# A change to a kernel

A Trainium2 kernel in raw Bass. Each change is traced through the code before it is run; then its result is given, and at the end why.

## The inputs

From the reference program:

~~~python
D_MODEL = 1024
BATCH = 1
SEQ = 512
DEPTH = 2
HEAD_DIM = 64
MLA_HEADS = 8
MLA_NOPE = 64
MLA_ROPE = 32
MLA_V = 64
MLA_Q_LORA = 384
MLA_KV_LORA = 256
ROPE_THETA = 10000.0
SWA_HEADS = 8
SWA_KV_HEADS = 2
SWA_WINDOW = 128
REL_BUCKETS = 32
REL_MAX_DIST = 128
FOX_HEADS = 16
D_FF = 4 * D_MODEL
D_PLE = 256
BLOCK_Q = 128
DN_ALPHA = (2 * DEPTH) ** 0.25
DN_BETA = (8 * DEPTH) ** -0.25
NORM_EPS = 1e-5
NEG_INF = -1e30
N_EVEN = (DEPTH + 1) // 2
N_ODD = DEPTH // 2
EVEN_SPLIT = (MLA_Q_LORA, MLA_KV_LORA, MLA_ROPE, SWA_HEADS * HEAD_DIM,
              SWA_KV_HEADS * HEAD_DIM, SWA_KV_HEADS * HEAD_DIM)
EVEN_IN = MLA_Q_LORA + MLA_KV_LORA + MLA_ROPE + (SWA_HEADS + 2 * SWA_KV_HEADS) * HEAD_DIM
EVEN_MIX = MLA_HEADS * MLA_V + SWA_HEADS * HEAD_DIM
ODD_SPLIT = (FOX_HEADS * HEAD_DIM, FOX_HEADS * HEAD_DIM, FOX_HEADS * HEAD_DIM, FOX_HEADS)
ODD_IN = 3 * FOX_HEADS * HEAD_DIM + FOX_HEADS
ODD_MIX = FOX_HEADS * HEAD_DIM
DEPTH_2 = 1
GLA_HEADS = 4
GLA_DK = 64
def setup_inputs(seed=0):
    out = dict(first_inputs(seed))
    for name, value in second_inputs(seed + 1).items():
        if name != "x":
            out[name + "_2"] = value
    return out
def setup_inputs(seed=0):
    import zlib
    import numpy as np
    out = dict(_drawn_inputs(seed))
    spreads = {}
    factors = {'ev_q_norm': 8.0,
     'ev_kv_norm': 8.0,
     'ev_sinks': 32.602,
     'ple_b_gate': 7.487,
     'b_gate_2': 8.0,
     'gla_norm_g_2': 7.882,
     'norm2_g_2': 4.797,
     'norm_f_g_2': 22.575,
     'rel_bias': 3.003}
    for name, (base, spread) in spreads.items():
        noise = np.random.default_rng([zlib.crc32(name.encode()), seed]).standard_normal(out[name].shape)
        drawn = base * np.exp(spread * noise) if base else spread * noise
        out[name] = __import__('jax').numpy.asarray(drawn.astype(out[name].dtype))
    for name, factor in factors.items():
        out[name] = (out[name] * factor).astype(out[name].dtype)
    return out
~~~

## The kernel

This version passes the check below. Parts that the changes do not touch are left out, as marked.

~~~python
from contextlib import ExitStack
import numpy as np
import concourse.bass as bass
from concourse import mybir
F32 = mybir.dt.float32
F32R = mybir.dt.float32r
ALU = mybir.AluOpType
ACT = mybir.ActivationFunctionType
P = 128
S = 512
T = S // P
D = 1024
KD = D // P
# ... lines 14 to 21 left out
HD = 64
MLA_H, SWA_H, FOX_H = 8, 8, 16
ROPE = 32
MLA_SCALE = (HD + ROPE) ** -0.5
Q_LORA, KV_LORA = 384, 256
# ... lines 27 to 34 left out
STAGES = [("cq", 4), ("ckv", 4), ("qs", 4), ("kn", 1), ("uq", 3), ("vm", 1), ("out0", 8),
# ... lines 36 to 38 left out
FIRST, CHUNKS = {}, 0
for _name, _n in STAGES:
    FIRST[_name] = CHUNKS
# ... lines 42 to 50 left out
LATENTS = (3, 4, 0, 1, 2)
# ... lines 52 to 55 left out
def kind_of(h):
    return "mla" if h < MLA_H else "swa" if h < FOX0 else "fox"
def block_order(kind):
    return WINDOW_ORDER if kind == "swa" else CAUSAL_ORDER
def item_slot(h):
    return h % 2 if h < MLA_H else h // 2 % 2
def prob_slots(h):
    return 3 if h < FOX0 else 4
def staged_count(h):
    if h < MLA_H:
        return h
    pair = (h - MLA_H) // 2
    if h < FOX0:
        return MLA_H + 1 + (0, 2, 3, 4)[pair]
    return MLA_H + 5 + 2 * ((h - FOX0) // 2 + 1)
# ... lines 71 to 76 stand in the diff
def out_tile(h):
    return h // 2 if h < FOX0 else (h - FOX0) // 2
class Order:
    def __init__(self, engine, sem):
        self.engine, self.sem, self.n, self.extra = engine, sem, 0, 0
    def __call__(self, instruction):
        self.n += 1
        instruction.then_inc(self.sem, 1)
        self.engine.wait_ge(self.sem, self.n + self.extra)
    def mark(self, instruction):
        self.n += 1
        instruction.then_inc(self.sem, 1)
    def settled(self):
        self.engine.wait_ge(self.sem, self.n + self.extra)
# ... lines 91 to 93 left out
def over_chunks(engine, a, b, body):
# ... lines 95 to 99 left out
    elif n:
# ... lines 101 to 104 left out
def program(nc, d, out):
    ctx = ExitStack()
    with ctx:
        def sb(name, shape, dt=F32, at=ctx):
            return at.enter_context(nc.sbuf_tensor(name, shape, dt))
        def sem(name):
            return ctx.enter_context(nc.semaphore(name))
# ... lines 112 to 117 left out
        IDENT = sb("IDENT", [P, P])
# ... lines 119 to 135 left out
        PS = ctx.enter_context(nc.psum_tensor("PS", [P, 8, S], F32))
        PSF = PS[:, :, :].rearrange("p b n -> p (b n)")
# ... lines 138 to 143 left out
        ROT = sb("ROT", [P, 4, S], at=prepare)
        CQ = sb("CQ", [P, T, Q_LORA + KV_LORA], at=prepare)
# ... lines 146 to 170 left out
        PTH = sb("PTH", [P, 2, 1280], F32R, at=attend)
        PTL = sb("PTL", [P, 2, 1280], F32R, at=attend)
        first = ExitStack()
        PB1 = sb("PB1", [P, 3, 1280], at=first)
        QM = sb("QM", [P, MLA_H, S], at=first)
        KMH = sb("KMH", [P, MLA_H, S], F32R, at=first)
        VM = sb("VM", [P, T, 512], at=first)
        QS = sb("QS", [P, T, S], at=first)
        KS = sb("KS", [P, S], at=first)
        VS = sb("VS", [P, T, P], at=first)
# ... lines 181 to 281 left out
        chunk_used = sem("chunk_used")
        const_landed = sem("const_landed")
        xs_landed = [sem(f"first_input_landed{j}") for j in range(4)]
        x_landed = sem("residual_landed")
        vec_landed = sem("vec_landed")
        gate_landed = sem("gate_landed")
        bias_out = sem("bias_out")
        bias_stored = sem("bias_stored")
        bias_landed = sem("bias_landed")
        idle_made = sem("idle_made")
        consts_made = sem("consts_made")
        xt_hi = sem("xt_hi")
        xt_ready = sem("xt_ready")
        yt_copied = sem("yt_copied")
# ... lines 296 to 301 stand in the diff
        lat_turned = sem("latent_turned")
        lat_hi = sem("latent_hi")
        lat_lo = sem("latent_lo")
        k_rotated = sem("k_rotated")
        k_turned_hi = sem("k_rotated_hi")
        k_turned_lo = sem("k_rotated_lo")
        keys_lo = sem("keys_lo")
        queries_out = sem("queries_out")
        values_out = sem("values_out")
        queries_summed = sem("queries_summed")
        late_rotated = sem("late_rotated")
        plain_out = sem("plain_out")
        first_staged = sem("first_staged")
# ... lines 315 to 317 left out
        masked = sem("masked")
# ... lines 319 to 325 left out
        pt_hi = sem("probs_hi")
        pt_lo = sem("probs_lo")
# ... lines 328 to 383 left out
        ve_own = sem("ve_own")
        pool_own = sem("pool_own")
        block = ctx.enter_context(nc.Block())
        BOUND = [(True, "layer", 0), (True, "layer", 1), (False, None, None), (True, "layer", 2),
# ... lines 388 to 390 left out
        def _(sp):
# ... lines 392 to 401 left out
            def load_row(h):
                if h == FOX0:
                    sp.wait_ge(rows_stored, 16)
                if h >= FOX0 + 2:
                    sp.wait_ge(masked, 4 * (h - 1))
# ... lines 407 to 420 left out
        def _(pool):
            own = Order(pool, pool_own)
            def cut(i, j):
                pool.wait_ge(landed[j % RAW], 16 * (j // RAW + 1) + 16 * i)
                if j >= WS:
                    pool.wait_ge(chunk_used, j - WS + 1 + RAW * i)
# ... lines 427 to 454 left out
            for half, (here, done) in enumerate(((half_landed, half_lo), (landed[0], lo_split))):
# ... lines 456 to 467 left out
            pool.wait_ge(plain_out, 4)
            pool.wait_ge(first_staged, 1)
            stage_mla(1)
            pool.wait_ge(plain_out, 5)
# ... lines 472 to 476 left out
            for s in range(15):
                h = s + 3
                if h < MLA_H:
                    pool.wait_ge(scored, 4 * (h - 1))
                    if h == 4:
                        pool.wait_ge(evac, E_FIRST)
# ... lines 483 to 485 left out
                elif h % 2 == 0 and h < FOX0:
                    pool.wait_ge(scored, 28 if h == MLA_H else 4 * (h - 2))
                    if h < MLA_H + 4:
                        stage_pair(h // 2 % 2, QS[:, (h - MLA_H) // 2, :], KS[:, :])
                    else:
                        stage_queries(h // 2 % 2, QS[:, (h - MLA_H) // 2, :])
                normalise(s + 1)
                p = (s + 1) // 2
                if s % 2 and p < 6:
                    if p >= 2:
                        pool.wait_ge(o_ready, 2 * p - 2)
                    stage_values(p % 2, VM[:, :, p * P:(p + 1) * P] if p < 4 else VS[:, :, :])
            c = FIRST["fox"] + 16
            over_chunks(pool, FIRST["out0"] + WS - 1, c + 3, cut)
            pool.wait_ge(evac, E_FOX - 3)
# ... lines 501 to 508 left out
            pool.wait_ge(evac, E_FOX - 1)
# ... lines 510 to 526 left out
        def _(pe):
            def mm(o, a, b, start, stop):
                return pe.matmul(o, a, b, start=start, stop=stop)
            def occupy(bank, n):
                for _ in range(n):
                    mm(PS[:, bank, :].rearrange("p (t n) -> p t n", t=T), IDLE[:, :],
                       IDLE[:, :].unsqueeze(1).to_broadcast([P, T, P]), True, True)
# ... lines 534 to 540 left out
            def features(c, bank, r=0, new=0, freed=None, late=None, steps=None):
                columns, k_tiles = (0, P, 2 * P, 3 * P), KD
                for k in range(k_tiles):
# ... lines 544 to 548 left out
                    for m, col in enumerate(columns):
# ... lines 550 to 556 left out
                    if k % 2:
                        x.then_inc(chunk_used, 1)
# ... lines 559 to 561 left out
            def tokens(c, bank, h=XTH, l=XTL, k_tiles=KD, new=0, steps=None, freed=None):
                for k in range(k_tiles):
# ... lines 564 to 575 left out
                    if k % 2:
                        x.then_inc(chunk_used, 1)
# ... lines 578 to 580 left out
            def wide(c, r, h, l, first, order=(0, 1, 2, 3), late=None):
# ... lines 582 to 586 left out
                x.then_inc(chunk_used, 1)
            def wide_tile(t, c, h, l, first, last):
                ts = slice(t * P, (t + 1) * P)
                for n in range(2):
                    w = slice(UNIT * n, UNIT * (n + 1))
                    x = mm3(PS[:, 2 * t + n, :], h[:, ts], l[:, ts],
                            WH[:, c % WS, w], WL[:, c % WS, w], first, last)
                return x
            def wide_end(c, a, b, parts_ready=None):
# ... lines 596 to 600 left out
                for t in range(T):
# ... lines 602 to 616 left out
                    x.then_inc(*((tile_done, 1) if t < T - 1 else (chunk_used, 2)))
# ... lines 618 to 622 left out
            def qk(h):
# ... lines 624 to 629 left out
                if h:
                    pe.wait_ge(masked, 4 * h)
                a = 0 if kind == "mla" else HD * (h % 2)
                rows = slice(a, a + (96 if kind == "mla" else HD))
                for step, (i, _) in enumerate(block_order(kind)):
# ... lines 635 to 639 left out
                    if kind == "mla":
                        kh, kl = KMH[rows, h, 0:n], key_lo(h)[rows, 0, 0:n]
                    else:
                        kh, kl = AKH[rows, s, k0:k0 + n], AKL[rows, s, k0:k0 + n]
                    x = mm3(o, AQH[rows, s, q], AQL[rows, s, q], kh, kl, True, kind != "fox")
                    if kind != "fox":
                        x.then_inc(scored, 1)
                    elif step % 2:
                        for j, _ in CAUSAL_ORDER[step - 1:step + 1]:
                            bank, col = CAUSAL_S[j]
                            diagonal = slice(col + j * P, col + (j + 1) * P)
                            x = mm(PS[:, bank, diagonal], IDENT_R[:, :], TRI_R[:, :], False, True)
                            x.then_inc(scored, 1)
            def turn(h):
                window = kind_of(h) == "swa"
# ... lines 655 to 667 stand in the diff
            def pv(h):
                window = kind_of(h) == "swa"
                s, v, bank = h % 2, h // 2 % 2, 6 + h % 2
                pe.wait_ge(pt_lo, h + 1)
                pe.wait_ge(vstaged, vstaged_count(h))
                if h >= 2:
                    pe.wait_ge(o_lo, h - 1)
                if window:
                    for kb in (0, 2, 1, 3):
                        n = min(2, T - kb) * P
                        p = slice(WINDOW_T[kb], WINDOW_T[kb] + n)
                        x = mm3(PS[:, bank, kb * P:kb * P + n], AVH[:, v, kb, :], AVL[:, v, kb, :],
                                PTH[:, s, p], PTL[:, s, p], kb == 0, kb == 3)
                else:
                    for kb in range(T):
                        n = S - kb * P
                        p = slice(CAUSAL_T[kb], CAUSAL_T[kb] + n)
                        x = mm3(PS[:, bank, kb * P:S], AVH[:, v, kb, :], AVL[:, v, kb, :],
                                PTH[:, s, p], PTL[:, s, p], kb == 0, kb == 3)
                x.then_inc(o_ready, 1)
            def attend(first):
                last = first + 15
                if first == 0:
                    occupy(3, 8)
                for h in range(first, last + 1):
                    if h + 2 <= last:
                        qk(h + 2)
                    if h == FOX0:
                        pe.wait_ge(evac, E_FOX)
                    elif h == 0:
                        pe.wait_ge(plain_out, 6)
                        pe.wait_ge(late_rotated, 1)
                    if h == first + 1:
                        if first == 0:
                            pe.wait_ge(plain_out, 7)
                            pe.wait_ge(evac, 5)
                        occupy(7, 5)
# ... lines 705 to 707 left out
                pv(last)
            def boundary(b, embed=None):
                add, kind, n = BOUND[b]
                if kind and not add:
                    pe.wait_ge(emb_z, 16)
                    occupy(4, 8)
                for t in range(T):
                    if kind and add and t >= 2:
                        if kind == "rms":
                            pe.wait_ge(var_ready, 4 * n + t + 1)
                            occupy(2 * t, 8 if t == 2 else 2)
                        elif not embed or t == 2:
                            pe.wait_ge(yt_copied, 5 * b + 1)
                            occupy(0, 7 if t == 2 else 2)
                    elif kind and not add and t:
                        pe.wait_ge(var_ready, 4 * n + t + 1)
                        occupy((2 * t + 4) % 8, 5)
                    if kind and t < T - 1:
                        pe.wait_ge(centred, 3 * n + t + 1)
                    elif kind:
# ... lines 728 to 730 left out
                    if not add and t == 0:
                        pe.wait_ge(emb_z, 16 if kind else 8)
                    src = YN[:, t, :] if kind == "rms" else X[:, t, :]
                    for k in range(KD):
                        o = turned_at(b, t) + P * k
                        x = pe.transpose(PSF[:, o:o + P], src[:, k * P:(k + 1) * P], IDENT[:, :])
# ... lines 737 to 746 left out
                else:
                    pe.wait_ge(yt_copied, 5 * b + 2)
                    occupy(0 if add else 4, 9)
# ... lines 750 to 778 left out
            def embed_tile(c, layer, half, t):
# ... lines 780 to 791 left out
                if t == T - 1:
                    pe.wait_ge(emb_tile, 8 * layer + 4 * half + 4)
                    pe.sem_inc(chunk_used, 1)
            def gate_half(c, new=0, freed=None):
# ... lines 796 to 800 left out
                for k in range(KD - 2):
# ... lines 802 to 809 left out
                    if k % 2:
                        x.then_inc(chunk_used, 1)
# ... lines 812 to 814 left out
                for t in range(T):
                    one(KD - 2, t)
                    x = one(KD - 1, t)
                    x.then_inc(*((gate_summed, 1) if t < T - 1 else (chunk_used, 1)))
# ... lines 819 to 823 left out
            def biases(n):
                pe.wait_ge(evac, 1)
                pe.wait_ge(const_landed, CONST_ALL)
                pe.wait_ge(consts_made, 1)
                if n:
                    pe.wait_ge(bias_out, n)
# ... lines 830 to 835 left out
            occupy(1, 18)
            c = FIRST["cq"]
            def opening(k, a, b, first):
                u = UNIT * (k % 2)
                for t in range(T):
                    ts = slice(t * P, (t + 1) * P)
                    mm(PS[:, 4 + t, 0:Q_LORA], a[:, k, ts], b[:, k // 2, u:u + Q_LORA], first, False)
                w = slice(u + Q_LORA, u + UNIT)
                return mm(PS[:, 0, :], b[:, k // 2, w], a[:, k, :], first, False)
            for ks in ((0,), (1,), (2, 3)):
# ... lines 846 to 858 left out
                if k % 2:
                    x.then_inc(chunk_used, 1)
            for k in range(4, KD):
# ... lines 862 to 865 left out
                for t in range(T):
                    ts = slice(t * P, (t + 1) * P)
                    mm3(PS[:, 4 + t, 0:Q_LORA], XTH[:, k, ts], XTL[:, k, ts],
                        WH[:, cc % WS, u:u + Q_LORA], WL[:, cc % WS, u:u + Q_LORA], k == 0, k == KD - 1)
                w = slice(u + Q_LORA, u + UNIT)
                x = mm3(PS[:, 0, :], WH[:, cc % WS, w], WL[:, cc % WS, w], XTH[:, k, :], XTL[:, k, :],
                        k == 0, k == KD - 1)
                if k % 2:
                    x.then_inc(chunk_used, 1)
            c = FIRST["ckv"]
            for k in range(KD):
                cc, u = c + k // 2, UNIT * (k % 2)
                if k % 2 == 0:
# ... lines 879 to 888 stand in the diff
                if k % 2:
# ... lines 890 to 924 stand in the diff
                if n % 2 == 0:
                    chunk(cc)
                for m in range(4):
                    w = slice(u + P * m, u + P * (m + 1))
                    if n in (3, 4):
                        k, ts = n - 3, slice(P * m, P * (m + 1))
                        x = mm3(PS[:, m, :], CTH[:, 3 + k, ts], CTL[:, 3 + k, ts],
                                WH[:, cc % WS, u:u + UNIT], WL[:, cc % WS, u:u + UNIT], k == 0, k == 1)
                    else:
                        k = n if n < 3 else n - 5
                        x = mm3(PS[:, 4 + m, :], WH[:, cc % WS, w], WL[:, cc % WS, w],
                                CTH[:, k, :], CTL[:, k, :], k == 0, k == 2)
                if n % 2:
                    x.then_inc(chunk_used, 1)
                elif n == 2:
                    x.then_inc(queries_out, 1)
                elif n == 4:
                    x.then_inc(values_out, 1)
# ... lines 943 to 949 stand in the diff
            pe.wait_ge(plain_out, 4)
            pe.wait_ge(evac, 4)
            late_piece(5)
            late_piece(6)
            pe.wait_ge(plain_out, 5)
            qk(0)
            late_piece(7)
            qk(1)
            attend(0)
            def block_end(b, name_out, name_up, name_down, groups, g0, k_tiles, k0):
                outward(FIRST[name_out], 16 if b == 0 else 32)
                boundary(b)
                hidden(FIRST[name_up], groups, g0, b + 2)
# ... lines 963 to 969 left out
            def forget_logits(_):
                pe.wait_ge(evac, 7)
# ... lines 972 to 976 left out
            def turn_logits(_):
                pe.wait_ge(gates_z, 2)
                for t in range(T):
                    x = pe.transpose(PS[:, 1, RANK * t:RANK * (t + 1)], ZT[:, t * P:(t + 1) * P],
                                     IDENT[0:RANK, 0:RANK])
                x.then_inc(gates_logit, 1)
            def forget_sums(_):
                pe.wait_ge(evac, 8)
# ... lines 985 to 999 left out
            pe.wait_ge(evac, 9)
            tokens(chunk0 + 16, 0)
            pe.wait_ge(evac, 10)
            def first_scores(h):
                pe.wait_ge(evac, E_FOX - 1)
# ... lines 1005 to 1013 left out
            def low_rank(_):
                pe.wait_ge(evac, 13)
# ... lines 1016 to 1020 left out
            def gates(_):
                pe.wait_ge(gla_prep, 2)
                for t in range(T):
                    x = mm(PSF[:, 2 * P * t:2 * P * (t + 1)], PAT[0:RANK + 1, t * P:(t + 1) * P],
# ... lines 1025 to 1029 left out
            pe.wait_ge(evac, 14)
# ... lines 1031 to 1037 left out
            def score(t):
                if t == 0:
                    occupy(6, 6)
# ... lines 1041 to 1049 left out
                for p in range(2):
                    x = pe.transpose(PS[:, 5, P * (p + 2):P * (p + 3)], KK[:, p, t * P:(t + 1) * P], IDENT[:, :])
# ... lines 1052 to 1076 left out
            def turn_output(t):
# ... lines 1078 to 1082 left out
                for f in range(GLA_H):
                    x = pe.transpose(PS[:, turned_bank(t), f * P:(f + 1) * P], OT[:, t, f * P:(f + 1) * P], IDENT[:, :])
# ... lines 1085 to 1102 left out
            first_out(3).then_inc(chunk_used, 1)
# ... lines 1104 to 1114 left out
        def _(ve):
            own = Order(ve, ve_own)
            M, A, SUB, MAX, MIN = ALU.mult, ALU.add, ALU.subtract, ALU.max, ALU.min
            def spread(ap, n, at=1):
                shape = list(ap.shape)
                return ap.unsqueeze(at).to_broadcast(shape[:at] + [n] + shape[at:])
            ve.memset(IDLE[:, :].bitcast(F32), 1.0).then_inc(idle_made, 1)
            ve.memset(EPS[:, 0:1], LN_EPS)
            ve.memset(EPS[:, 1:2], RMS_EPS)
            for k in range(2):
                ve.wait_ge(xt_hi, k + 1)
                ve.tensor_tensor(XTL[:, k, :], XS[:, k, :], XTH[:, k, :].bitcast(F32), SUB).then_inc(xt_ready, 1)
            for j in range(1, 4):
                w = slice(2 * j, 2 * j + 2)
                ve.wait_ge(xt_hi, j + 2)
                ve.tensor_tensor(XTL[:, w, :], XS[:, w, :], XTH[:, w, :].bitcast(F32), SUB).then_inc(xt_ready, 2)
            ve.wait_ge(const_landed, CONST_ALL)
            ve.tensor_copy(IDENT_R[:, :], IDENT[:, :])
            ve.tensor_copy(TRI_R[:, :], TRI)
# ... lines 1134 to 1141 stand in the diff
            for n in range(4):
                ve.wait_ge(bias_made, n + 1)
                ve.tensor_scalar(QM[:, 2 * n:2 * n + 2, 0:3 * P], PS[:, 6:8, 0:3 * P], -1.0, None,
# ... lines 1145 to 1154 stand in the diff
                x = ve.bn_stats(CBN[:, T + t, :], CQ[:, t, Q_LORA:])
            own(x)
            for j in range(8):
                x = ve.bn_aggr(CMV[:, j, :], CBN[:, j, :])
            own(x)
            own(ve.tensor_tensor(CMV[:, :, 0], CMV[:, :, 0], CMV[:, :, 0], M))
            ve.tensor_tensor(CMV[:, :, 1], CMV[:, :, 0], CMV[:, :, 1], A).then_inc(lat_sq, 1)
            ve.wait_ge(lat_std, 1)
            own(ve.reciprocal(CRS[:, :], CSTD[:, :]))
            for j in range(8):
# ... lines 1165 to 1174 stand in the diff
            ve.wait_ge(k_turned_hi, 1)
# ... lines 1176 to 1188 stand in the diff
                b, hs = slice(4 + h % 4, 4 + h % 4 + n), slice(h, h + n)
                own.mark(ve.scalar_tensor_tensor(turned_part(h, n), PS[96:P, b, :], -MLA_SCALE,
                                                 spread(rope_s, n), M, M))
                ve.scalar_tensor_tensor(QM[HD:96, hs, :], PS[HD:96, b, :], -MLA_SCALE, spread(rope_k, n),
                                        M, M).then_inc(done, 1)
                own.settled()
            def rope_sum(h, n):
# ... lines 1196 to 1201 stand in the diff
            ve.wait_ge(plain_out, 4)
            own(ve.tensor_copy(AQH[0:96, 0, :], QM[0:96, 0, :]))
            ve.tensor_tensor(AQL[0:96, 0, :], QM[0:96, 0, :], AQH[0:96, 0, :].bitcast(F32),
                             SUB).then_inc(first_staged, 1)
            rope_sum(2, 2).then_inc(queries_summed, 1)
            ve.wait_ge(queries_summed, 1)
            def sums(h):
                kind, s = kind_of(h), h % prob_slots(h)
                ve.wait_ge(expd, 4 * (h + 1))
                if kind == "swa":
                    ve.wait_ge(sunk, h - 7)
                    own(ve.tensor_tensor(SM[:, s, :], SM[:, s, :], ES[:, s, :], A))
                ve.reciprocal(SM[:, s, :], SM[:, s, :]).then_inc(summed, 1)
            def mask(h):
# ... lines 1216 to 1218 left out
                elif h >= 3:
# ... lines 1220 to 1222 left out
                for i, in_bank in block_order(kind):
# ... lines 1224 to 1229 left out
                    elif kind == "swa":
# ... lines 1231 to 1234 left out
                    ve.wait_ge(scored, 4 * h + in_bank)
                    x = ve.tensor_tensor_reduce(out=probs(h)[:, at:at + n], in0=PS[:, bank, col:col + n],
                                                in1=other, scale=1.0, scalar=init, op0=A, op1=MIN,
                                                accum_out=MN[:, s, i:i + 1])
                    x.then_inc(masked, 1)
            def exp_bias(h):
                if h >= FOX0:
                    s = h % prob_slots(h)
                    ve.wait_ge(masked, 4 * (h + 1))
                    cq = CTOK[:, :, h - FOX0:h - FOX0 + 1]
                    nb, mn = (v[:, s, :].unsqueeze(2) for v in (NB, MN))
                    own(ve.tensor_tensor(nb, mn, cq, SUB))
                    ve.tensor_tensor(nb, nb, cq, A).then_inc(biased, 1)
# ... lines 1248 to 1254 stand in the diff
                ve.wait_ge(o_hi, h + 1)
                ve.tensor_tensor(XTL[rows, tile, :], PS[rows, 6 + h % 2, :],
                                 XTH[rows, tile, :].bitcast(F32), SUB).then_inc(o_lo, 1)
            def attend(first):
                last = first + 15
                mask(first)
                exp_bias(first)
                if first == 0:
                    sums(first)
                    ve.wait_ge(chunk_used, FIRST["out0"])
                    rope(4, 2, late_rotated)
                mask(first + 1)
                exp_bias(first + 1)
                if first == 0:
                    rope(6, 2, evac)
                    ve.wait_ge(evac, 5)
# ... lines 1271 to 1282 stand in the diff
                    probs_lo(h)
                    if h == 0:
                        ve.wait_ge(late_rotated, 1)
                        rope_sum(4, 4).then_inc(evac, 1)
                        ve.wait_ge(evac, E_FIRST)
                out_lo(last - 1)
                out_lo(last)
            attend(0)
            added = [0]
            def affine(n, t):
                if t < T - 1:
                    ve.wait_ge(centred, 3 * n + t + 1)
                else:
# ... lines 1296 to 1298 left out
            def boundary(b, end, embedding_layer=None):
                add, kind, n = BOUND[b]
                layer = kind == "layer"
                def residual(t):
                    if add:
                        if t < T - 1:
                            ve.wait_ge(tile_done, 3 * added[0] + t + 1)
                        else:
                            ve.wait_ge(chunk_used, end)
                        a = ALPHA if layer else 1.0
                        if layer:
                            sums = PSF[:, D * t:D * (t + 1)]
# ... lines 1311 to 1314 left out
                        else:
                            ve.scalar_tensor_tensor(X[:, t, :], X[:, t, :], a, PSF[:, D * t:D * (t + 1)],
# ... lines 1317 to 1321 left out
                def normed_tile(t):
                    x, scale_t, done = X[:, t, :], RSTD[:, t:t + 1], last_centred if t == T - 1 else centred
                    if layer:
                        ve.tensor_scalar(x, PSF[:, D * t:D * (t + 1)], MV[:, t, 0:1], scale_t,
                                         A, M).then_inc(done, 1)
                    elif b < 7:
# ... lines 1328 to 1336 left out
                if kind:
                    for t in range(T):
                        residual(t)
                        if t and add:
                            scale(t - 1)
                    scale(T - 1)
                if b < 7:
                    for k in range(KD):
                        if k == 0:
# ... lines 1346 to 1349 left out
                            elif kind:
                                own(ve.tensor_scalar(YT[:, 0, :], YT[:, 0, :], GAINS[:, n, 0:1], None, M))
                        elif kind:
# ... lines 1353 to 1364 left out
                added[0] += add
            def squares(c, r0, g, r):
                ve.wait_ge(chunk_used, c + 4 * (g + 1) + 8 * r)
# ... lines 1368 to 1401 left out
            def split_hidden(c, k_tiles):
                with ve.Fori(0, k_tiles // 2 - 1) as r:
                    own.extra = 2 * r
                    for k in (2, 3):
                        ve.wait_ge(chunk_used, c + k - 1 + 2 * r)
# ... lines 1407 to 1419 left out
            def embedding(c, layer, b):
                for half in range(2):
                    w = slice(UNIT * half, UNIT * (half + 1))
                    n = 8 * layer + 4 * half
                    for t in range(T):
                        if t < T - 1:
                            ve.wait_ge(gate_summed, 6 * layer + 3 * half + t + 1)
                        else:
                            ve.wait_ge(chunk_used, c + 4 * half + 5)
# ... lines 1429 to 1464 left out
            ve.wait_ge(chunk_used, c + 4)
            ve.tensor_scalar(QF[:, 0:4, :], PS[:, 0:4, :], -HD ** -0.5, None, M).then_inc(evac, 1)
# ... lines 1467 to 1475 left out
            ve.wait_ge(chunk_used, c + 8)
            ve.tensor_scalar(QF[:, 4:8, :], PS[:, 4:8, :], -HD ** -0.5, None, M).then_inc(evac, 1)
# ... lines 1478 to 1480 left out
            ve.wait_ge(chunk_used, c + 12)
            ve.tensor_copy(KF[:, 0:4, :], PS[:, 0:4, :]).then_inc(evac, 1)
            ve.wait_ge(chunk_used, c + 16)
            ve.tensor_copy(KF[:, 4:8, :], PS[:, 4:8, :]).then_inc(evac, 1)
            ve.wait_ge(chunk_used, c + 20)
            ve.tensor_copy(VF[:, :, 0:UNIT], PS[:, 0:4, :]).then_inc(evac, 1)
# ... lines 1487 to 1502 left out
            ve.wait_ge(chunk_used, c + 4)
            ve.tensor_scalar(QG[:, :, :], PS[:, 0:2, :], DK ** -0.5, None, M)
            ve.tensor_copy(KG[:, :, :], PS[:, 2:4, :]).then_inc(evac, 1)
# ... lines 1506 to 1510 left out
            own(ve.tensor_copy(gl, PSF[:, 0:T * 2 * P]))
            x = ve.scalar_tensor_tensor(ga, gl, -1.0, gl, M, MAX)
            x.then_inc(gla_prep, 1)
            ve.wait_ge(chunk_used, c + 8)
            own(ve.tensor_copy(VH[:, :, :], PS[:, 4:8, :]))
            ve.tensor_tensor(VL[:, :, :], PS[:, 4:8, :], VH[:, :, :].bitcast(F32), SUB).then_inc(evac, 1)
# ... lines 1517 to 1527 left out
            for n, (o, src) in enumerate(((QI, QG), (KI, KG))):
# ... lines 1529 to 1630 left out
        def _(act):
# ... lines 1632 to 1640 left out
            for k, here in enumerate((xs_half, xs_landed[0])):
                act.wait_ge(here, 16)
                act.copy(XTH[:, k, :], XS[:, k, :]).then_inc(xt_hi, 1)
            for j in range(1, 4):
                w = slice(2 * j, 2 * j + 2)
                act.wait_ge(xs_landed[j], 16)
                act.copy(XTH[:, w, :], XS[:, w, :]).then_inc(xt_hi, 1)
            act.wait_ge(landed[2], 16)
            act.wait_ge(hi_split, 4)
            act.wait_ge(chunk_used, 1)
            act.copy(WH[:, 0, :], RW[:, 2, :]).then_inc(hi_split, 2)
            load(ONEHOT[:, :], d["onehot"], const_landed)
            load(REL[:, :], d["rel"], const_landed)
            load(IDENT[:, :], d["ident"], const_landed)
# ... lines 1655 to 1660 left out
            load(SINK[:, :], d["sinks"].to_broadcast([P, SWA_H]), const_landed)
            load(X[:, :, :], d["x"], x_landed)
            act.wait_ge(bias_out, 4)
            act.dma_start(d["bias_rows"], QM[:, :, 0:3 * P]).then_inc(bias_stored, 16)
            act.wait_ge(bias_stored, 16)
            load(BIAS[:, :, :], d["bias_skew"], bias_landed)
            act.wait_ge(k_rotated, 1)
            act.copy(KMH[HD:96, 0, :], ROT[HD:96, 2, :]).then_inc(k_turned_hi, 1)
            act.wait_ge(lat_sq, 1)
            act.activation(CSTD[:, :], CMV[:, :, 1], F.Sqrt, bias=EPS[:, 0:1]).then_inc(lat_std, 1)
            def spread_key(o, i, n):
                return act.copy(o, i.bitcast(F32).unsqueeze(1).to_broadcast([96 - HD, n, S]))
            act.wait_ge(k_turned_hi, 1)
            spread_key(KMH[HD:96, 1:, :], KMH[HD:96, 0, :], MLA_H - 1)
# ... lines 1675 to 1686 stand in the diff
            act.wait_ge(queries_out, 1)
            queries(0, 4)
            act.wait_ge(values_out, 1)
            act.copy(VM[:, :, :], PS[:, 0:4, :]).then_inc(plain_out, 1)
            def exps(h):
                kind, s = kind_of(h), h % prob_slots(h)
                at = (WINDOW_AT + [896]) if kind == "swa" else (CAUSAL_AT + [1280])
                bias = NB if kind == "fox" else MN
                if kind == "fox":
                    act.wait_ge(biased, h + 1 - FOX0)
                for done, (i, _) in enumerate(block_order(kind)):
                    if kind != "fox":
                        act.wait_ge(masked, 4 * h + done + 1)
                    p = probs(h)[:, at[i]:at[i + 1]]
                    act.activation(p, p, F.Exp, bias=bias[:, s, i:i + 1], scale=-1.0,
                                   accum_out=SM[:, s, i:i + 1]).then_inc(expd, 1)
                if kind == "swa":
                    g = swa_head(h)
                    act.activation(ES[:, s, :], MN[:, s, :], F.Exp, bias=SINK[:, g:g + 1]).then_inc(sunk, 1)
            def normalise_last(h):
                if h < MLA_H:
                    act.wait_ge(summed, h + 1)
                    p = probs(h)[:, CAUSAL_AT[T - 1]:1280]
                    act.activation(p, p, F.Copy,
                                   scale=SM[:, h % prob_slots(h), T - 1:T]).then_inc(last_normed, 1)
            def probs_hi(h):
                n = 896 if kind_of(h) == "swa" else 1280
# ... lines 1714 to 1720 stand in the diff
                act.copy(XTH[rows, tile, :], PS[rows, 6 + h % 2, :]).then_inc(o_hi, 1)
            def attend(first):
                last = first + 15
                exps(first)
                if first == 0:
                    normalise_last(first)
                    act.wait_ge(chunk_used, FIRST["out0"])
                    queries(4, 2)
                exps(first + 1)
                if first == 0:
                    queries(6, 2)
                else:
                    act.wait_ge(chunk_used, FIRST["fox"] + 24)
                    act.copy(VF[:, :, UNIT:], PS[:, 4:8, :]).then_inc(evac, 1)
                for h in range(first, last + 1):
# ... lines 1736 to 1739 left out
                    if h + 2 <= last:
                        exps(h + 2)
                out_hi(last - 1)
                out_hi(last)
# ... lines 1744 to 1749 left out
            def boundary(b):
                add, kind, n = BOUND[b]
                layer = kind == "layer"
                def deviation(t):
                    act.wait_ge(var_ready, 4 * n + t + 1)
                    if layer:
                        own(act.activation(YN[:, t, :], PSF[:, D * t:D * (t + 1)], F.Square,
                                           bias=MV[:, t, 0:1], accum_out=MV[:, t, 1:2]))
                    else:
                        own(act.activation(YN[:, t, :], X[:, t, :], F.Square, accum_out=MV[:, t, 1:2]))
                    act.activation(STD[:, t:t + 1], MV[:, t, 1:2], F.Sqrt, scale=1.0 / D,
                                   bias=EPS[:, 0 if layer else 1:1 if layer else 2]).then_inc(std_ready, 1)
                def copy_out(t, ks=slice(0, KD)):
                    act.wait_ge(x_turned, 4 * b + t + 1)
# ... lines 1764 to 1776 stand in the diff
                        for k in range(1, KD):
                            if k == 2:
                                copy_out(T - 1, slice(KD // 2, KD))
                                act.wait_ge(yt_copied, 5 * b + 5)
                            y = YT[:, k, :]
                            if layer:
                                x = act.activation(y, y, F.Identity, bias=BIASES[:, n, k:k + 1],
                                                   scale=GAINS[:, n, k:k + 1])
                            else:
                                x = act.activation(y, y, F.Copy, scale=GAINS[:, n, k:k + 1])
                            x.then_inc(yt_ready, 1)
                    else:
                        copy_out(T - 1, slice(KD // 2, KD))
            def embedding_inputs(layer, tiles_split):
# ... lines 1791 to 1794 left out
                act.copy(EH[:, :, :], ER[:, :, :]).then_inc(emb_hi, 1)
# ... lines 1796 to 1836 left out
            act.wait_ge(chunk_used, FIRST["gla"] + 12)
# ... lines 1838 to 1845 left out
            def copy_banks(o, chunks):
                act.wait_ge(chunk_used, chunks)
                for m in range(4):
                    act.copy(o[:, m, :], PS[:, m, :]).then_inc(mix_out, 1)
            def query_parts(t):
# ... lines 1851 to 1853 left out
                for e in range(2):
                    k = slice(GCH * e, GCH * (e + 1))
                    act.copy(QEH[:, e, :, k], QIH[:, :, k].bitcast(F32))
                    x = act.copy(QEL[:, e, :, k], QIL[:, :, k].bitcast(F32))
                x.then_inc(gla_parts, 1)
            def output_out(t):
                act.wait_ge(gla_out, t + 1)
                act.copy(OT[:, t, :], PS[:, 6, :]).then_inc(out_copied, 1)
# ... lines 1862 to 1864 left out
            def output_hi(t):
                act.wait_ge(out_turned, t + 1)
                act.copy(OH[:, :, t * P:(t + 1) * P],
# ... lines 1868 to 1891 left out
            for f in range(T):
                act.wait_ge(conv_done, f + 1)
                act.copy(XTH[:, 4 + f, :], CV[:, f, :]).then_inc(conv_hi, 1)
            boundary(6)
            vectors(7)
            def gate(g, bank, r):
                if g:
                    act.wait_ge(relued, 16 + g + 2 * r)
                act.wait_ge(chunk_used, FIRST["ffn"] + 4 * (g + 1) + 8 * r)
# ... lines 1901 to 1913 left out
def stream_of(i):
    w = i["ev_w_in"][0]
    c_q, c_kv, k_r, q_s, k_s, v_s = np.split(w, np.cumsum([Q_LORA, KV_LORA, ROPE, 512, P]), axis=1)
    swap = lambda v: np.concatenate([v[..., ROPE // 2:], v[..., :ROPE // 2]], -1)
    pairs = lambda v, ax: np.take(v, [j for p in range(4) for j in (p, p + 4)], axis=ax)
    q_s = pairs(q_s.reshape(D, SWA_H, HD), 1).reshape(D, 512)
# ... lines 1920 to 1922 left out
    uq = i["ev_w_uq"][0].reshape(Q_LORA, MLA_H, HD + ROPE)
    uq = np.concatenate([uq, swap(uq[..., HD:])], -1).reshape(Q_LORA, MLA_H * P)
    ukv = i["ev_w_ukv"][0].reshape(KV_LORA, MLA_H, 2, HD)
    uq, values = by_group(uq), by_group(ukv[:, :, 1].reshape(KV_LORA, 512))
    parts += [by_group(ukv[:, :, 0].reshape(KV_LORA, 512)), uq[:3], values, uq[3:]]
    wo = i["ev_w_out"][0]
    wo = np.concatenate([wo[:512], pairs(wo[512:].reshape(SWA_H, HD, D), 0).reshape(512, D)], 0)
# ... lines 1930 to 2008 left out
~~~

## The check

Each version is built for the chip and then run in the instruction-level simulator with its race detector on. The run must end, and the outputs must be finite and agree with the reference within bounds. A version can fail by a data race, a semaphore race, a deadlock, NaN or inf, wrong values, a read of memory that it has not written, or a refusal by the build. The simulator fills memory that was never written with NaN and refuses most reads of bytes that still belong to an earlier tile. The race detector takes semaphore waits and drains, with what follows from them, as order. Queue order serves between TensorE's matmuls and transposes, except in the row-tile case below; on another engine it does not order a compute instruction's write after an earlier compute instruction's read, whatever the distance. It also counts as data races, when nothing orders them, two engines on one PSUM bank and 32-partition quadrant, reads included; two matmuls from different row tiles of one tiling mode into one bank and quadrant; and two Pool instructions in which different Q7 cores both read or both write the same 16 partitions, the cores being counted from each operand's start partition. A wait on an engine's compute instruction covers its earlier compute instructions. Most reads of SBUF or PSUM bytes last written under another tensor's name are refused, padding included.

## Change 1, to the kernel above

~~~diff
--- before.py
+++ after.py
@@ -71,6 +71,8 @@
 def vstaged_count(h):
     pair = h // 2
     return min(pair + 1, 6) if h < FOX0 else pair - 1
+def turned_col(h):
+    return 0 if h % 16 == 14 else 3 * S
 def swa_head(h):
     j = (h - MLA_H) // 2
     return j + 4 * (h % 2)
@@ -296,6 +298,7 @@
         yt_ready = sem("yt_ready")
         bias_made = sem("bias_made")
         evac = sem("evacuated")
+        bank_out = sem("first_banks_out")
         lat_sq = sem("latent_squares")
         lat_std = sem("latent_std")
         lat_normed = sem("latent_normed")
@@ -655,13 +658,15 @@
                 pe.wait_ge(normed, h + 1)
                 if h < MLA_H:
                     pe.wait_ge(last_normed, h + 1)
-                if h:
-                    pe.wait_ge(pt_lo, h)
+                if h % 16 == 14:
+                    pe.wait_ge(masked, 4 * (h + 2))
+                elif h:
+                    pe.wait_ge(pt_lo, h - 1 if h % 16 == 15 else h)
                 at, to = (WINDOW_AT, WINDOW_T) if window else (CAUSAL_AT, CAUSAL_T)
                 for i in range(T):
                     k0 = max(0, i - 1) if window else 0
                     for kb in range(k0, i + 1):
-                        o = 3 * S + to[kb] + P * (i - kb)
+                        o = turned_col(h) + to[kb] + P * (i - kb)
                         p = at[i] + P * (kb - k0)
                         x = pe.transpose(PSF[:, o:o + P], probs(h)[:, p:p + P], IDENT[:, :])
                 x.then_inc(turned, 1)
@@ -879,10 +884,12 @@
                     chunk(cc)
                 for t in range(T):
                     if k == 0 and t == 3:
-                        pe.wait_ge(evac, 1)
+                        pe.wait_ge(bank_out, 1)
                     ts = slice(t * P, (t + 1) * P)
                     mm3(PS[:, 1 + t, 0:384], XTH[:, k, ts], XTL[:, k, ts],
                         WH[:, cc % WS, u:u + 384], WL[:, cc % WS, u:u + 384], k == 0, k == KD - 1)
+                if k == 0:
+                    pe.wait_ge(bank_out, 2)
                 w = slice(u + 320, u + 448)
                 x = mm3(PS[:, 5, :], WH[:, cc % WS, w], WL[:, cc % WS, w], XTH[:, k, :], XTL[:, k, :],
                         k == 0, k == KD - 1)
@@ -890,35 +897,42 @@
                     x.then_inc(chunk_used, 1)
                     biases(k // 2)
             c = FIRST["qs"]
-            occupy(0, 4)
-            pe.wait_ge(bias_out, 4)
+            def turn_latent(n):
+                f = LATENTS[n]
+                for t in range(T):
+                    x = pe.transpose(PS[:, 2 + n, t * P:(t + 1) * P], CQ[:, t, f * P:(f + 1) * P], IDENT[:, :])
+                x.then_inc(lat_turned, 1)
             for k in range(KD):
                 cc, u = c + k // 2, UNIT * (k % 2)
                 if k % 2 == 0:
                     chunk(cc)
-                for m in range(4):
-                    if k == 0 and m == 3:
-                        pe.wait_ge(evac, 2)
+                for m in (2, 0, 1, 3) if k == 0 else range(4):
+                    if k == 0 and m == 0:
+                        pe.wait_ge(bias_out, 4)
+                    elif k == 0 and m == 3:
+                        pe.wait_ge(bank_out, 3)
                     w = slice(u + P * m, u + P * (m + 1))
                     x = mm3(PS[:, (6 + m) % 8, :], WH[:, cc % WS, w], WL[:, cc % WS, w],
                             XTH[:, k, :], XTL[:, k, :], k == 0, k == KD - 1)
                 if k % 2:
                     x.then_inc(chunk_used, 1)
-            pe.wait_ge(evac, 2)
-            pe.wait_ge(lat_normed, 1)
-            for n, f in enumerate(LATENTS):
-                if n == 4:
-                    pe.wait_ge(evac, 3)
-                for t in range(T):
-                    x = pe.transpose(PS[:, 2 + n, t * P:(t + 1) * P], CQ[:, t, f * P:(f + 1) * P], IDENT[:, :])
-                x.then_inc(lat_turned, 1)
+                if k == 5:
+                    pe.wait_ge(evac, 2)
+                    pe.wait_ge(lat_normed, 1)
+                    for n in range(4):
+                        turn_latent(n)
             pe.wait_ge(lat_lo, 2)
             chunk(FIRST["kn"])
             for k in range(2):
-                for m in range(4):
+                for m in (2, 3, 0, 1):
+                    if k == 0 and m == 0:
+                        pe.wait_ge(bank_out, 4)
                     w = slice(UNIT * k + P * m, UNIT * k + P * (m + 1))
                     x = mm3(PS[:, m, :], WH[:, FIRST["kn"] % WS, w], WL[:, FIRST["kn"] % WS, w],
                             CTH[:, 3 + k, :], CTL[:, 3 + k, :], k == 0, k == 1)
+                if k == 0:
+                    pe.wait_ge(evac, 3)
+                    turn_latent(4)
             x.then_inc(chunk_used, 1)
             def late_piece(n):
                 cc, u = FIRST["uq"] + n // 2, UNIT * (n % 2)
@@ -943,7 +957,7 @@
             pe.wait_ge(lat_lo, 5)
             for n in range(3):
                 late_piece(n)
-            pe.wait_ge(plain_out, 3)
+            pe.wait_ge(plain_out, 2)
             pe.wait_ge(keys_lo, 4)
             late_piece(3)
             late_piece(4)
@@ -1134,8 +1148,10 @@
             ve.tensor_copy(CHUNKTRI_R[:, :], CHUNKTRI[:, :])
             ve.tensor_scalar(NSINK[:, :], SINK[:, :], -1.0, None, M).then_inc(consts_made, 1)
             ve.wait_ge(chunk_used, FIRST["ckv"])
-            ve.tensor_copy(KS[:, :], PS[:, 0, :])
-            ve.tensor_copy(CQ[:, :, 0:Q_LORA], PS[:, 4:8, 0:Q_LORA]).then_inc(evac, 1)
+            ve.tensor_copy(CQ[:, 0, 0:Q_LORA], PS[:, 4, 0:Q_LORA]).then_inc(bank_out, 1)
+            ve.tensor_copy(CQ[:, 1, 0:Q_LORA], PS[:, 5, 0:Q_LORA]).then_inc(bank_out, 1)
+            ve.tensor_copy(CQ[:, 2:, 0:Q_LORA], PS[:, 6:8, 0:Q_LORA])
+            ve.tensor_copy(KS[:, :], PS[:, 0, :]).then_inc(evac, 1)
             ve.wait_ge(evac, 1)
             for t in range(T):
                 ve.bn_stats(CBN[:, t, :], CQ[:, t, 0:Q_LORA])
@@ -1145,10 +1161,12 @@
                                  M).then_inc(bias_out, 1)
             ve.wait_ge(chunk_used, FIRST["qs"])
             rope_k, rope_s = ROPET[HD:96, :], ROPET[96:P, :]
-            ve.tensor_copy(VS[:, :, :], PS[:, 1:5, KV_LORA:384])
+            ve.tensor_copy(VS[:, 0, :], PS[:, 1, KV_LORA:384])
+            ve.tensor_copy(CQ[:, 0, Q_LORA:], PS[:, 1, 0:KV_LORA]).then_inc(bank_out, 1)
+            ve.tensor_copy(VS[:, 1:, :], PS[:, 2:5, KV_LORA:384])
             ve.tensor_tensor(ROT[HD:96, 0, :], PS[HD:96, 5, :], rope_k, M)
             ve.tensor_tensor(ROT[HD:96, 1, :], PS[96:P, 5, :], rope_s, M)
-            ve.tensor_copy(CQ[:, :, Q_LORA:], PS[:, 1:5, 0:KV_LORA]).then_inc(evac, 1)
+            ve.tensor_copy(CQ[:, 1:, Q_LORA:], PS[:, 2:5, 0:KV_LORA]).then_inc(evac, 1)
             ve.wait_ge(evac, 2)
             ve.tensor_tensor(ROT[HD:96, 2, :], ROT[HD:96, 0, :], ROT[HD:96, 1, :], A).then_inc(k_rotated, 1)
             for t in range(T):
@@ -1165,10 +1183,11 @@
                 w = slice(0, Q_LORA) if j < T else slice(Q_LORA, Q_LORA + KV_LORA)
                 x = ve.tensor_scalar(CQ[:, j % T, w], CQ[:, j % T, w], CRS[:, j:j + 1], None, M)
             x.then_inc(lat_normed, 1)
-            ve.wait_ge(chunk_used, FIRST["kn"])
-            ve.tensor_scalar(QS[:, 2:4, :], PS[:, 0:2, :], -HD ** -0.5, None, M)
-            ve.tensor_scalar(QS[:, 0:2, :], PS[:, 6:8, :], -HD ** -0.5, None, M).then_inc(evac, 1)
             for n, f in enumerate(LATENTS):
+                if n == 4:
+                    ve.wait_ge(chunk_used, FIRST["kn"])
+                    ve.tensor_scalar(QS[:, 2:4, :], PS[:, 0:2, :], -HD ** -0.5, None, M).then_inc(bank_out, 1)
+                    ve.tensor_scalar(QS[:, 0:2, :], PS[:, 6:8, :], -HD ** -0.5, None, M).then_inc(evac, 1)
                 ve.wait_ge(lat_hi, n + 1)
                 ve.scalar_tensor_tensor(CTL[:, f, :], PS[:, 2 + n, :], GAIN[:, f:f + 1],
                                         CTH[:, f, :].bitcast(F32), M, SUB).then_inc(lat_lo, 1)
@@ -1176,13 +1195,12 @@
             ve.tensor_tensor(key_lo(0)[HD:96, 0, :], ROT[HD:96, 2, :], KMH[HD:96, 0, :].bitcast(F32),
                              SUB).then_inc(k_turned_lo, 1)
             for e in range(2):
-                ve.wait_ge(plain_out, 2 + e)
+                ve.wait_ge(plain_out, 1 + e)
                 for m in range(0, T, 2):
                     h = 2 * m + e
                     ve.tensor_tensor(key_lo(h, 3)[0:HD, 0::2, :], PS[HD * e:HD * (e + 1), m:m + 2, :],
                                      KMH[0:HD, h:h + 3:2, :].bitcast(F32), SUB).then_inc(keys_lo, 1)
             ve.wait_ge(bias_landed, 16)
-            ve.wait_ge(plain_out, 1)
             def turned_part(h, n):
                 return ROT[HD:96, h % 4:h % 4 + n, :]
             def rope(h, n, done):
@@ -1196,6 +1214,7 @@
                 q = QM[HD:96, h:h + n, :]
                 return ve.tensor_tensor(q, q, turned_part(h, n), A)
             ve.wait_ge(queries_out, 1)
+            ve.wait_ge(k_turned_lo, 1)
             rope(0, 4, evac)
             ve.wait_ge(evac, 4)
             own(rope_sum(0, 2))
@@ -1248,7 +1267,7 @@
             def probs_lo(h):
                 n = 896 if kind_of(h) == "swa" else 1280
                 ve.wait_ge(pt_hi, h + 1)
-                ve.tensor_tensor(PTL[:, h % 2, 0:n], PSF[:, 3 * S:3 * S + n],
+                ve.tensor_tensor(PTL[:, h % 2, 0:n], PSF[:, turned_col(h):turned_col(h) + n],
                                  PTH[:, h % 2, 0:n].bitcast(F32), SUB).then_inc(pt_lo, 1)
             def out_lo(h):
                 rows, tile = slice(HD * (h % 2), HD * (h % 2 + 1)), out_tile(h)
@@ -1271,12 +1290,13 @@
                 else:
                     sums(first)
                 for h in range(first, last + 1):
-                    if h + 1 < MLA_H:
+                    early = h + 1 < MLA_H or h + 2 >= last
+                    if early and h < last:
                         sums(h + 1)
                     if h + 2 <= last:
                         mask(h + 2)
                         exp_bias(h + 2)
-                    if MLA_H <= h + 1 <= last:
+                    if not early:
                         sums(h + 1)
                     if h >= first + 2:
                         out_lo(h - 2)
@@ -1675,12 +1695,12 @@
             for n, f in enumerate(LATENTS):
                 act.wait_ge(lat_turned, n + 1)
                 act.activation(CTH[:, f, :], PS[:, 2 + n, :], F.Copy, scale=GAIN[:, f:f + 1]).then_inc(lat_hi, 1)
+            act.wait_ge(chunk_used, FIRST["uq"])
+            for e in range(2):
+                act.copy(KMH[0:HD, e::2, :], PS[HD * e:HD * (e + 1), 0:4, :]).then_inc(plain_out, 1)
             act.wait_ge(k_turned_lo, 1)
             spread_key(XTH[HD:96, T + 1:, :], key_lo(0)[HD:96, 0, :], T - 1)
             spread_key(XTL[HD:96, T:, :], key_lo(0)[HD:96, 0, :], T).then_inc(plain_out, 1)
-            act.wait_ge(chunk_used, FIRST["uq"])
-            for e in range(2):
-                act.copy(KMH[0:HD, e::2, :], PS[HD * e:HD * (e + 1), 0:4, :]).then_inc(plain_out, 1)
             def queries(h, n):
                 b = slice(4 + h % 4, 4 + h % 4 + n)
                 act.activation(QM[0:HD, h:h + n, :], PS[0:HD, b, :], F.Copy, scale=-MLA_SCALE).then_inc(plain_out, 1)
@@ -1714,7 +1734,7 @@
                 act.wait_ge(turned, h + 1)
                 if h >= 2:
                     act.wait_ge(o_ready, h - 1)
-                act.copy(PTH[:, h % 2, 0:n], PSF[:, 3 * S:3 * S + n]).then_inc(pt_hi, 1)
+                act.copy(PTH[:, h % 2, 0:n], PSF[:, turned_col(h):turned_col(h) + n]).then_inc(pt_hi, 1)
             def out_hi(h):
                 rows, tile = slice(HD * (h % 2), HD * (h % 2 + 1)), out_tile(h)
                 act.wait_ge(o_ready, h + 1)
@@ -1764,13 +1784,15 @@
                     o = turned_at(b, t)
                     src = PSF[:, o:o + D].rearrange("p (k n) -> p k n", k=KD)
                     act.copy(YT[:, ks, t * P:(t + 1) * P], src[:, ks, :]).then_inc(yt_copied, 1)
+                first_copy = T if kind and not add else 2
                 for t in range(T):
                     if kind:
                         deviation(t)
-                    if b < 7 and t >= 2:
+                    if b < 7 and t >= first_copy:
                         copy_out(t - 2)
                 if b < 7:
-                    copy_out(T - 2)
+                    for t in range(T - 1) if first_copy == T else (T - 2,):
+                        copy_out(t)
                     copy_out(T - 1, slice(0, KD // 2))
                     if kind:
                         act.wait_ge(yt_copied, 5 * b + 4)
~~~

### Trace

**Step 1. The hunks.**
1. `turned_col(h)`: 0 for h = 14, 30 (PSUM banks 0-2), otherwise `3 * S` (banks 3-5).
2. New semaphore `bank_out`.
3. `turn`: h%16 = 14 waits `masked` 4(h+2), h%16 = 15 waits `pt_lo` h-1; output at `turned_col(h)`.
4. PE ckv: bank 4 waits `bank_out` 1, bank 5 `bank_out` 2.
5. PE qs: `occupy(0, 4)` removed, k = 0 order (2,0,1,3), latent transposes 0-3 moved to k = 5. PE kn: order (2,3,0,1), `bank_out` 4, `turn_latent(4)` after k = 0.
6. PE before `late_piece(3)`: `plain_out` 3 becomes 2.
7. VE cq evacuation split; `bank_out` 1, 2.
8. VE ckv evacuation split; `bank_out` 3.
9. VE `QS` evacuation moved to n = 4; `bank_out` 4.
10. VE `plain_out` waits 1+e; `plain_out` 1 wait removed.
11. VE waits `k_turned_lo` 1 before `rope(0, 4, evac)`.
12. `probs_lo` reads `turned_col(h)`.
13. `sums` placement.
14. ACT `KMH` copies moved ahead of `spread_key`.
15. `probs_hi` reads `turned_col(h)`.
16. ACT `copy_out` order when `kind and not add`.

**Step 2. ckv, banks 1-5.** Banks 1-3 are not read by the cq evacuation, which reads 4-7 and 0. Bank 4 (t = 3) waits `bank_out` 1, the copy of `PS[:, 4]`. Bank 5 waits `bank_out` 2, the copy of `PS[:, 5]`. `biases(0)` at k = 1 waits `evac` 1, now on the `KS` copy, the last of the four; it covers banks 6, 7 and 0 for all later PE work. Both new waits match their readers.

**Step 3. qs, first trip.** m = 2 writes bank 0, last read by the `KS` copy, covered by `evac` 1. m = 0 writes bank 6 after `bias_out` 4, and m = 1 writes bank 7 behind it. m = 3 writes bank 1 after `bank_out` 3, on the `CQ[:, 0, Q_LORA:]` copy, which follows the `VS[:, 0]` read of bank 1. VE waits `chunk_used` FIRST["qs"], raised at ckv k = 7, so no cycle forms.

**Step 4. Latent transposes at k = 5.** They write banks 2-5 after `evac` 2, which covers all VE reads of banks 2-5. `lat_normed` needs `lat_std` from ACT, which needs `bias_out` 4, the bias DMA and `k_rotated`; none depends on PE beyond ckv. The open qs groups sit in banks 6, 7, 0, 1, so their written-bits are untouched.

**Step 5. kn.** PE waits `lat_lo` 2: VE has finished n = 0, 1, reading banks 2 and 3, each after `lat_hi`. k = 0 writes banks 2, 3 and reads `CTH/CTL[:, 3]`, produced by n = 0 (f = 3). Banks 0, 1 wait `bank_out` 4. VE reaches n = 4 after `lat_hi` 4, which depends on transposes already issued, and `chunk_used` FIRST["kn"] from qs k = 7. `turn_latent(4)` writes bank 6 after `evac` 3; `lat_hi` 5 follows. kn k = 1 writes banks 2, 3, 0, 1 while ACT and VE read bank 6, and earlier 4, 5: no shared bank. `late_piece(0)` waits `lat_lo` 5. No cycle, no conflict.

**Step 6. `plain_out` renumbered.** Before: 1 = key spread, 2 and 3 = `KMH` copies, 4 = `queries(0, 4)`. After: 1 and 2 = `KMH` copies, 3 = spread, 4 unchanged. VE e = 0 waits 1 and reads partitions 0-63 of banks 0-3 while ACT copy e = 1 reads partitions 64-127: different quadrants. PE waits 2 and `keys_lo` 4 before writing banks 0-3; both readers are covered. `qk(0)` waits `plain_out` 5, which covers the spread. The second `spread_key` names `XTL[HD:96, T:, :]`, so `key_lo(0)` lies by elimination in `XTH[:, T]`, partitions 64-95; VE's `key_lo` writes that raise `keys_lo` use rows 0-63. The definition of `key_lo` is left out.

**Step 7. The removed `ve.wait_ge(plain_out, 1)`; what else went with the old waits?** `rope(0, 4)` writes `ROT[HD:96, 0:4]`. The VE read of `ROT[HD:96, 2]` is covered by the new `k_turned_lo` wait; the ACT read by `k_turned_hi`. `rope` also reads `PS[96:P, 4:8]` and `PS[HD:96, 4:8]` while ACT `queries(0, 4)` reads `PS[0:HD, 4:8]`: different quadrants. `rope` writes `QM[HD:96]`, read by the bias DMA; `bias_landed` follows `bias_stored`. These close.

**Step 8. XTH/XTL overwritten by the key parts.** PE qs reads `XTH[:, k, :]` and `XTL[:, k, :]` on all partitions for k = 4..7. The VE write `key_lo(0)[HD:96, 0, :]` follows the VE wait `chunk_used` FIRST["kn"] at n = 4, so it is after qs. The ACT spreads follow `chunk_used` FIRST["uq"]. Ordered.

**Step 9. ACT latent loop against VE.** ACT n = 4 reads bank 6 after `lat_turned` 5, which follows `evac` 3, the VE read of banks 6-7. ACT n = 0..3 reads banks 2-5 while VE at n = 4 has already waited `lat_hi` 4. No overlap.

**Step 10. `turn(14)` into banks 0-2.** It waits `masked` 64: all masks of heads 0..15, the last readers of the score banks. No `qk` follows in this pass, since h + 2 ≤ 15 ends at h = 13. Head 14 is swa, 896 columns, banks 0-1; head 30 uses 1280 columns, banks 0-2, after `masked` 128. The bank tables `CAUSAL_S` are left out. VE issues `mask(15)` in trip h = 13, needing only `scored`. `turn(15)` writes banks 3-4 after `pt_lo` 14, the VE read for head 13, which follows `pt_hi` 14. Readers of head 14 use banks 0-1 meanwhile. `pv(14)` waits `pt_lo` 15 and `pv(15)` waits 16, so later writers of banks 0-5 are ordered. `PTH` reuse keeps the `o_ready` h-1 wait.

**Step 11. `sums` order.** first = 0: h = 0..6 early, 7..12 late; h = 13 early gives `sums(14)` before `mask(15)`; h = 14 gives `sums(15)`; h = 15 none. The count and order are unchanged. Can `sums(14)` before `mask(15)` block? It needs `expd` 60 and `sunk` 7 from `exps(14)`, issued in ACT trip h = 12, which needs `masked` 60 (VE trip 12) and `probs_hi(12)` or earlier. `sums(15)` needs `exps(15)`, in ACT trip 13, behind at most `probs_hi(13)`, needing `turn(13)`, which waits `pt_lo` 13 from VE trip 12 and `normed` 14 from `sums(13)`. With first = 16, `exps(30)` waits `biased` from trip 28. No cycle. The `mask` slot waits are left out; `mask(15)` now comes after `sums(14)`, a later position than before. The ACT loop lines 1736-1739 and PE lines 705-707 are left out.

**Step 12. Boundary copies.** For `kind and not add`: before, dev 0, 1, 2, copy 0, dev 3, copy 1, copy 2, copy 3a. After, dev 0-3, then copies 0, 1, 2, 3a. The `yt_copied` counts keep their meaning. Does `deviation(3)` need a copy? It waits `var_ready`; for `kind and not add`, PE's `occupy` in the tile loop waits only `var_ready` and the one before the loop `emb_z`, and its `yt_copied` wait is under `add` or after the tile loop. Copies only move later, and PE writes that follow wait `5 * b + 2`. VE's lines for `var_ready` in this case are left out; the printed lines show no dependence on `yt_copied`.

**Step 13. Forecast.** Every new access found a closing wait, and no semaphore gained a second unordered producer: `bank_out` comes from VE alone. The riskiest new access is `turn(14)` writing banks 0-2, closed by `pe.wait_ge(masked, 4 * (h + 2))`; next is kn reusing banks 0-1, closed by `bank_out` 4. A pass is expected, with residual risk in the omitted lines.

Verdict before the run: it passes the check (chance of passing: 70 in 100).

### Result

The version passed the check. It also gave the right result on a Trainium2 chip.

## Why change 1 passed

A near version failed with a data race:

~~~text
RaceCondition: Single-core race (core 0)
WRITE(ROT) without proper synchronization with prior op READ(ROT) which is DVE instruction #62, but this WRITE is only synchronized with DVE instructions through #61.
Prior Instruction I-8470 : DVE TensorTensor wait:S[k_rotated_hi]>=1 out=[dt.float32r@XTH_set+264192:[[4096, 32], [1, 512]]] in=[dt.float32@ROT_set+132096:[[2048, 32], [1, 512]], dt.float32@KMH_set+262144:[[4096, 32], [1, 512]]] op=AluOpType.subtract  update:S[k_rotated_lo]++1
[cut]
~~~

From that version to this one:

~~~diff
--- before.py
+++ after.py
@@ -1215,4 +1215,5 @@
                 return ve.tensor_tensor(q, q, turned_part(h, n), A)
             ve.wait_ge(queries_out, 1)
+            ve.wait_ge(k_turned_lo, 1)
             rope(0, 4, evac)
             ve.wait_ge(evac, 4)
~~~

The most fragile place was `rope(0, 4, evac)`. Through `turned_part` it writes `ROT[HD:96, 0:4, :]`, which includes the slot `ROT[HD:96, 2, :]` that VE read earlier in `ve.tensor_tensor(key_lo(0)[HD:96, 0, :], ROT[HD:96, 2, :], ...).then_inc(k_turned_lo, 1)`. Both instructions are on VE. The check's rule is that queue order on an engine other than TensorE does not order a compute instruction's write after an earlier compute instruction's read.

In the kernel before the change, VE waited on `plain_out` (2, 3 and 1) ahead of `rope`. ACT raised those counts only after `act.wait_ge(k_turned_lo, 1)`, so the read was covered through ACT. The change moves the `KMH` copies ahead of that ACT wait. VE now waits for `plain_out` 1 and 2 only, which no longer follow `k_turned_lo`.

The added `ve.wait_ge(k_turned_lo, 1)` restores the order. The near version lacks it, and its message shows the result. The prior read is I-8470, DVE instruction #62: a subtract that reads `ROT` and `KMH` and increments `k_rotated_lo`, the name of `k_turned_lo`. The write is synchronized only through #61. The writing instruction is cut from the message; it is likely the first `scalar_tensor_tensor` of `rope(0, 4, evac)`.

The trace in hindsight. The forecast was right. Step 7 decided it: the `ROT[HD:96, 2]` read is "covered by the new `k_turned_lo` wait". Step 13 ranked `turn(14)` and kn as riskiest and omitted this access, the only one a run shows failing without its wait.

Step 10 overstates that `mask(15)` needs "only `scored`": `mask` has an `elif h >= 3:` branch whose lines are left out, and step 11 itself speaks of slot waits there. 

Step 6 placed `key_lo(0)` in `XTH[:, T]` by elimination. I-8470 confirms it: offset 264192 = 64 × 4096 + 4 × 512, so partition 64, tile 4. Steps 10, 11 and 12 rested on left-out lines (`CAUSAL_S`, the `mask` waits, the ACT and PE loop lines, `var_ready`). The pass settles that they raise no race or cycle in the check, and the chip run gave the right result.

To carry over. When increments of a shared counter such as `plain_out` are reordered or a wait on it is removed, list what each old wait covered through the other engine's earlier waits. That includes a VectorE write over bytes that VectorE itself read earlier, which the check does not accept on queue order alone.
